# A change to a kernel

A Trainium2 kernel in Tile for eight cores. Each change is traced through the code before it is run; then its result is given, and at the end why.

## The inputs

From the reference program:

~~~python
D_MODEL = 1024
BATCH = 1
SEQ = 2048
DEPTH = 1
MIX_WIDTH = D_MODEL
SB_WIDTH = D_MODEL // 2
SB_HEADS = 8
SB_HEAD_DIM = SB_WIDTH // SB_HEADS
POOL_WIDTH = MIX_WIDTH - SB_WIDTH
POOL_WINDOWS = (2, 4, 8, 16)
POOL_GROUPS = len(POOL_WINDOWS)
POOL_GROUP_DIM = POOL_WIDTH // POOL_GROUPS
IN_WIDTH = 3 * SB_WIDTH + POOL_WIDTH
D_FF = -(-8 * D_MODEL // (3 * 256)) * 256
Q_BLOCK = 128
N_MOD = 6
EPS = 1e-6
kernel_name = "hybrid_stickbreak_pool_block"
_drawn_inputs = setup_float32
def setup_float32(seed: int = 0) -> dict:
    key = jax.random.key(0)
    ks = jax.random.split(key, 16)
    f32 = jnp.float32
    def nrm(k, shape, fan_in):
        return jax.random.normal(k, shape, f32) * fan_in ** -0.5
    def gain(k):
        return 1.0 + 0.05 * jax.random.normal(k, (DEPTH, D_MODEL), f32)
    return {
        "x": jax.random.normal(ks[0], (BATCH, SEQ, D_MODEL), f32),
        "c": jax.random.normal(ks[1], (BATCH, D_MODEL), f32),
        "w_cond": nrm(ks[2], (DEPTH, D_MODEL, N_MOD * D_MODEL), D_MODEL),
        "b_cond": 0.01 * jax.random.normal(ks[3], (DEPTH, N_MOD * D_MODEL), f32),
        "g_mix_pre": gain(ks[4]),
        "g_mix_post": gain(ks[5]),
        "w_in": nrm(ks[6], (DEPTH, D_MODEL, IN_WIDTH), D_MODEL),
        "w_pool": nrm(ks[7], (DEPTH, POOL_GROUPS, POOL_GROUP_DIM, POOL_GROUP_DIM), POOL_GROUP_DIM),
        "pool_scale": 1.0 + 0.1 * jax.random.normal(ks[8], (DEPTH, POOL_WIDTH), f32),
        "w_out": nrm(ks[9], (DEPTH, MIX_WIDTH, D_MODEL), MIX_WIDTH),
        "g_ffn_pre": gain(ks[10]),
        "g_ffn_post": gain(ks[11]),
        "w_gate": nrm(ks[12], (DEPTH, D_MODEL, D_FF), D_MODEL),
        "w_up": nrm(ks[13], (DEPTH, D_MODEL, D_FF), D_MODEL),
        "w_down": nrm(ks[14], (DEPTH, D_FF, D_MODEL), D_FF),
    }
def setup_float32(seed=0):
    import zlib
    import numpy as np
    out = dict(_drawn_inputs(seed))
    spreads = {}
    factors = {'b_cond': 3.724}
    for name, (base, spread) in spreads.items():
        noise = np.random.default_rng([zlib.crc32(name.encode()), seed]).standard_normal(out[name].shape)
        drawn = base * np.exp(spread * noise) if base else spread * noise
        out[name] = __import__('jax').numpy.asarray(drawn.astype(out[name].dtype))
    for name, factor in factors.items():
        out[name] = (out[name] * factor).astype(out[name].dtype)
    return out
def setup_inputs():
    return {k: jnp.asarray(v).astype(jnp.bfloat16) for k, v in setup_float32(0).items()}
~~~

## The kernel

This version passes the check below.

~~~python
import numpy as np
import ml_dtypes
from concourse import mybir
import concourse.bass as bass
from concourse.masks import make_identity
from concourse.libnrt import PhysicalAddress, get_dma_mask_from_physical, logical_to_physical_core_id
A = mybir.AluOpType
F = mybir.ActivationFunctionType
AX = mybir.AxisListType
BF = mybir.dt.bfloat16
F32 = mybir.dt.float32
EPS = 1e-6
WINS = (2, 4, 8, 16)
NFF = 22
NKT = 8
def input_shard_spec():
    eight = ("core_a", "core_b", "hbm")
    return {"w_cond": (None, eight, None), "c": (None, eight)}
def _bands():
    main = np.zeros((8, 2, 128, 4, 128), np.float32)
    halo = np.zeros((8, 3, 128, 4, 128), np.float32)
    j = np.arange(128)
    for r in range(8):
        for c in range(2):
            t = c * 1024 + r * 128 + j
            for g, win in enumerate(WINS):
                cnt = np.minimum(t + 1, win).astype(np.float32)
                for i in range(128):
                    main[r, c, i, g] = np.where((i <= j) & (i > j - win), 1.0 / cnt, 0.0) - (i == j)
                for p in range(16):
                    row = np.where(p - 16 > j - win, 1.0 / cnt, 0.0)
                    if r > 0:
                        halo[r, c, (r - 1) * 16 + p, g] = row
                    elif c == 1:
                        halo[r, 2, 7 * 16 + p, g] = row
    t = np.concatenate([main, halo], axis=1).transpose(0, 2, 1, 3, 4).reshape(1024, 5 * 512)
    return np.ascontiguousarray(t.astype(ml_dtypes.bfloat16))
def kernel(tc, ins, outs):
    with tc.manual_schedule(engines={mybir.EngineType.PE, mybir.EngineType.Activation, mybir.EngineType.DVE, mybir.EngineType.Pool, mybir.EngineType.SP}):
        _body(tc, ins, outs)
def _body(tc, ins, outs):
    nc = tc.nc
    G = [list(range(8))]
    out = outs[0]
    x = ins["x"]
    w_in = ins["w_in"]
    bands_d = nc.inline_tensor(_bands(), name="bands")
    A2A = dict(rearrange="R p S f -> S p R f")
    AG = dict(repeat="R p f -> S p R f")
    HAL = dict(repeat="R p f -> S (R p) f")
    def coll(dsts, srcs, pats):
        with tc.collective(replica_groups=G, shared_outs=dsts, sems=1) as cc:
            yield
            n = 0
            for d, src, pat in zip(dsts, srcs, pats):
                n += cc.remote_dma_broadcast_einops(d, src, remote_sem=cc.sems[0], **pat)
            cc.wait_inc(cc.sems[0], n, acquire=dsts)
        yield
    with tc.sbuf_pool(name="sb", bufs=1) as sb, tc.psum_pool(name="ps", bufs=1) as ps:
        def pd():
            return ps.tile([128, 512], F32, name="d", bufs=2)
        def pg():
            return ps.tile([128, 512], F32, name="g", bufs=2)
        def pz():
            return ps.tile([128, 512], F32, name="z", bufs=2)
        def pt():
            return ps.tile([128, 512], BF, name="t", bufs=1)
        def pat():
            return ps.tile([128, 512], BF, name="avb", tag="av", bufs=1)
        def pa():
            return ps.tile([128, 512], F32, name="av", tag="av", bufs=1)
        regA = sb.tile([128, 22528], BF, name="regA")
        win_t = regA[:, 0:16384].rearrange("p (k f) -> p k f", k=8)
        wc_t = regA[:, 16384:22528]
        wup = regA[:].rearrange("p (k f) -> p k f", k=8)
        wgate_t = sb.tile([128, 22528], BF, name="wgate")
        wgate = wgate_t[:].rearrange("p (k f) -> p k f", k=8)
        wout = sb.tile([128, 8, 1024], BF, name="wout")
        wpool = sb.tile([128, 4, 128], BF, name="wpool")
        xs = sb.tile([128, 2, 1024], BF, name="xs")
        band = sb.tile([128, 5, 4, 128], BF, name="band", tag="bx", bufs=1)
        ident = sb.tile([128, 128], BF, name="ident")
        onesb = sb.tile([128, 128], BF, name="onesb")
        onesf = sb.tile([128, 1], F32, name="onesf")
        nhalf = sb.tile([128, 1], F32, name="nhalf")
        maskb = sb.tile([128, 128], BF, name="maskb")
        ccol = sb.tile([128, 1], BF, name="ccol")
        vrow = sb.tile([128, 128], BF, name="vrow")
        vcol = sb.tile([128, 128], F32, name="vcol")
        rcvs = sb.tile([128, 3072], BF, name="rcvs")
        rcv = [rcvs[:, c * 1536:(c + 1) * 1536].rearrange("p (r f) -> p r f", r=8) for c in range(2)]
        kk = sb.tile([128, 2048], BF, name="kk")
        us = [sb.tile([128, 512], BF, name=f"us{c}") for c in range(2)]
        hal = [sb.tile([128, 512], BF, name=f"hal{c}") for c in range(2)]
        jk = sb.tile([128, 512], BF, name="jk")
        mods = sb.tile([128, 48], F32, name="mods")
        acol = sb.tile([128, 2, 8], F32, name="acol")
        sc = sb.tile([128, 1], BF, name="sc")
        sg0 = sb.tile([128, 1], F32, name="sg0")
        nc.vector.memset(nhalf[:], -0.5)
        nc.scalar.activation(sg0[:], nhalf[:], F.Sigmoid)
        nc.vector.memset(onesb[:], 1.0)
        nc.vector.memset(onesf[:], 1.0)
        nc.vector.memset(vrow[:], 0.0)
        nc.vector.memset(us[0][:], 0.0)
        make_identity(nc, ident[:])
        wrm = pd()
        def warm(n):
            for _ in range(n):
                nc.tensor.matmul(wrm[:], lhsT=onesb[:], rhs=us[0][:], start=True, stop=True)
        warm(10)
        nc.sync.dma_start(out=ccol[:], in_=ins["c"][0, :].rearrange("(p o) -> p o", o=1))
        nc.sync.dma_start(out=wc_t[:, 0:1024], in_=ins["w_cond"][0, :, 0:1024])
        nc.sync.dma_start(out=wc_t[:, 1024:2048], in_=ins["w_cond"][0, :, 1024:2048])
        pid = nc.sync.partition_id()
        nc.sync.dma_start(out=xs[:, 0], in_=x[0, bass.ds(pid * 128, 128), :])
        nc.scalar.dma_start(out=vrow[0:48, :], in_=ins["b_cond"][0, :].rearrange("(r f) -> r f", f=128))
        for i, n in enumerate(("g_mix_pre", "g_mix_post", "g_ffn_pre", "g_ffn_post")):
            nc.scalar.dma_start(out=vrow[48 + 8 * i:56 + 8 * i, :], in_=ins[n][0, :].rearrange("(r f) -> r f", f=128))
        nc.scalar.dma_start(out=vrow[80:84, :], in_=ins["pool_scale"][0, :].rearrange("(r f) -> r f", f=128))
        def load_win(k):
            nc.sync.dma_start(out=win_t[:, k, 0:1536], in_=w_in[0, k * 128:(k + 1) * 128, 0:1536])
        load_win(0)
        def ms_tile():
            return sb.tile([128, 1], F32, name="ms", bufs=4)
        def rstd_a(ms):
            t = sb.tile([128, 1], F32, name="rt", bufs=2)
            if len(ms) == 1:
                nc.vector.tensor_scalar(t[:], ms[0], EPS, None, A.add)
            else:
                nc.vector.tensor_scalar(t[:], ms[0], ms[1], EPS, A.add, A.add)
            return t
        def rstd_b(t):
            r = sb.tile([128, 1], F32, name="rr", bufs=2)
            nc.gpsimd.tensor_tensor(r[:], t[:], nhalf[:], A.pow)
            return r
        def transp8(src_bf, alt=False):
            tps = [ps.tile([128, 512], BF, name="db", tag="d", bufs=2) for _ in range(2)] if alt else [pt(), pat()]
            for k in range(8):
                nc.tensor.transpose(tps[k // 4][:, (k % 4) * 128:(k % 4 + 1) * 128], src_bf[:, k * 128:(k + 1) * 128], ident[:])
            return tps
        def evac_mod(tps, a, sh):
            hT = sb.tile([128, 8, 128], BF, name="hT", bufs=2)
            for k in range(4):
                nc.scalar.activation(hT[:, k], tps[0][:, k * 128:(k + 1) * 128], F.Identity, bias=sh[:, k:k + 1], scale=a[:, k:k + 1])
                j = k + 4
                nc.vector.tensor_scalar(hT[:, j], tps[1][:, k * 128:(k + 1) * 128], a[:, j:j + 1], sh[:, j:j + 1], A.mult, A.add)
            return hT
        nc.scalar.activation(sg0[:], ccol[:], F.Sigmoid)
        nc.vector.tensor_tensor(sc[:], ccol[:], sg0[:], A.mult)
        def mod_mm(lo, hi, tile):
            for j in range(lo, hi):
                nc.tensor.matmul(tile[:, j - lo:j - lo + 1], lhsT=wc_t[:, j * 128:(j + 1) * 128], rhs=sc[:], start=True, stop=True)
        def mod_fin(lo, hi, mg):
            nc.vector.tensor_reduce(mods[:, lo:hi], mg[:].rearrange("p r f -> p f r"), AX.X, A.add)
            nc.vector.tensor_tensor(mods[:, lo:hi], mods[:, lo:hi], vcol[:, lo:hi], A.add)
        pm = pa()
        mod_mm(0, 16, pm)
        warm(4)
        msa = sb.tile([128, 16], F32, name="msa")
        mga = sb.tile([128, 8, 16], F32, name="mga")
        nc.vector.tensor_copy(msa[:], pm[:, 0:16])
        nc.vector.tensor_copy(win_t[:, 1, 0:1], msa[:, 0:1])
        load_win(1)
        nc.sync.dma_start(out=xs[:, 1], in_=x[0, bass.ds(pid * 128 + 1024, 128), :])
        for k in range(2, 8):
            load_win(k)
        def load_u(k):
            nc.sync.dma_start(out=win_t[:, k, 1536:2048], in_=w_in[0, k * 128:(k + 1) * 128, 1536:2048])
        for k in range(8):
            load_u(k)
        xns = []
        def x_chain(c):
            ms = [ms_tile(), ms_tile()]
            for h in range(2):
                nc.scalar.activation(jk[:], xs[:, c, h * 512:(h + 1) * 512], F.Square, scale=1.0 / 32, accum_out=ms[h][:])
            r = rstd_b(rstd_a([ms[0][:], ms[1][:]]))
            xn = sb.tile([128, 1024], BF, name="xn", bufs=1)
            nc.vector.tensor_scalar(xn[:], xs[:, c], r[:], None, A.mult)
            xns.append(xn)
        g0 = coll([mga[:]], [msa[:]], [AG])
        next(g0)
        next(g0)
        x_chain(0)
        for _ in g0:
            pass
        e1src = [[None], [None]]
        e1 = [coll([rcv[c][:]], e1src[c], [A2A]) for c in range(2)]
        next(e1[0])
        vtb = ps.tile([128, 512], BF, name="vtb", tag="g", bufs=2)
        nc.tensor.transpose(vtb[:, 0:128], vrow[:], ident[:])
        nc.vector.tensor_copy(vcol[:], vtb[:, 0:128])
        tp0 = transp8(xns[0])
        warm(3)
        mod_fin(0, 16, mga)
        nc.vector.scalar_tensor_tensor(acol[:, 0], mods[:, 8:16], 1.0, vcol[:, 48:56], A.add, A.mult)
        hT0 = evac_mod(tp0, acol[:, 0], mods[:, 0:8])
        x_chain(1)
        nc.gpsimd.memset(maskb[:], 0.0)
        nc.gpsimd.affine_select(maskb[:], maskb[:], [[-1, 128]], A.is_gt, -1e30, base=0, channel_multiplier=1)
        nc.gpsimd.memset(kk[64:128, :], 0.0)
        NM = 3
        mbuf = [sb.tile([128, 513], F32, name=f"m{i}") for i in range(NM)]
        pbuf = [sb.tile([128, 513], F32, name=f"P{i}") for i in range(4)]
        for i in range(NM):
            nc.vector.memset(mbuf[i][:, 512:513], 1.0)
        def proj_units(c, hT, mk):
            qp, kp = mk(), mk()
            vp = pg()
            for k in range(8):
                for h in range(8):
                    t = (qp, kp)[h // 4]
                    nc.tensor.matmul(t[:, (h % 4) * 128:(h % 4 + 1) * 128], lhsT=win_t[:, k, h * 128:(h + 1) * 128],
                                     rhs=hT[:, k], start=(k == 0 and h % 4 == 0), stop=(k == 7), skip_group_check=True)
                nc.tensor.matmul(vp[:], lhsT=hT[:, k], rhs=win_t[:, k, 1024:1536], start=(k == 0), stop=(k == 7))
                yield
            snd = sb.tile([128, 2048], BF, name="snd", tag="scr", bufs=1)[:, 0:1536].rearrange("p (h f) -> p h f", h=8)
            sv = snd.rearrange("p (a b) f -> p b a f", b=2)
            for b in range(2):
                nc.scalar.copy(sv[0:64, b, :, 0:128], qp[64 * b:64 * b + 64, :].rearrange("p (a t) -> p a t", a=4))
                nc.vector.tensor_copy(sv[64:128, b, :, 0:128], kp[64 * b:64 * b + 64, :].rearrange("p (a t) -> p a t", a=4))
            nc.scalar.copy(snd[:, :, 128:192], vp[:].rearrange("p (h f) -> p h f", h=8))
            if c == 0:
                nc.vector.memset(wc_t[:, 2048:2049], 0.0)
            e1src[c][0] = snd
            if c == 1:
                yield
            for _ in e1[c]:
                pass
            yield
        def copy_k(c):
            nc.vector.tensor_copy(kk[0:64, c * 1024:(c + 1) * 1024].rearrange("p (r t) -> p r t", r=8), rcv[c][64:128, :, 0:128])
        def u_units(c, hT):
            up = pg()
            for k in range(8):
                nc.tensor.matmul(up[:], lhsT=hT[:, k], rhs=win_t[:, k, 1536:2048], start=(k == 0), stop=(k == 7))
                if k % 2 == 1:
                    yield
            nc.scalar.copy(us[c][:], up[:])
            yield
        gg = []
        msb = sb.tile([128, 32], F32, name="msb")
        mgb = sb.tile([128, 8, 32], F32, name="mgb")
        xb = coll([mgb[:], hal[0][:]], [msb[:], us[0][112:128, :]], [AG, HAL])
        yb = coll([hal[1][:]], [us[1][112:128, :]], [HAL])
        def mods_b1():
            pm = pg()
            mod_mm(16, 48, pm)
            yield
            nc.scalar.copy(msb[:], pm[:, 0:32])
            yield
        def mods_b2():
            mod_fin(16, 48, mgb)
            nc.vector.scalar_tensor_tensor(acol[:, 1], mods[:, 32:40], 1.0, vcol[:, 64:72], A.add, A.mult)
            gcs = []
            for i, (mo, go) in enumerate(((16, 56), (40, 72))):
                gc = sb.tile([128, 8], BF, name=f"gc{i}")
                nc.vector.tensor_tensor(gc[:], mods[:, mo:mo + 8], vcol[:, go:go + 8], A.mult)
                gcs.append(gc)
            yield
            for i in range(2):
                g = sb.tile([128, 1024], BF, name=f"gg{i}")
                for h in range(2):
                    gp = pg()
                    for j in range(4):
                        k = h * 4 + j
                        nc.tensor.matmul(gp[:, j * 128:(j + 1) * 128], lhsT=gcs[i][:, k:k + 1].to_broadcast([128, 128]), rhs=ident[:], start=True, stop=True, skip_group_check=True)
                    nc.scalar.copy(g[:, h * 512:(h + 1) * 512], gp[:])
                    if h == 0:
                        yield
                gg.append(g)
                yield
        pieces = []
        for tb in range(16):
            L = (tb + 1) * 128
            top = (L - 1) // 512
            for j in range(top, -1, -1):
                lo, hi = j * 512, min(j * 512 + 512, L)
                pieces.append(dict(tb=tb, lo=lo, n=hi - lo, diag=hi == L, first=j == top, last=j == 0))
        NC0 = sum(p["tb"] < 8 for p in pieces)
        NP = len(pieces)
        avt = {}
        def att_z(q):
            p = pieces[q]
            tb, lo, n = p["tb"], p["lo"], p["n"]
            z = pd() if q < 4 else pz()
            nc.tensor.matmul(z[:, 0:n], lhsT=rcv[tb // 8][:, tb % 8, 0:128], rhs=kk[:, lo:lo + n], start=True, stop=not p["diag"], skip_group_check=True)
            if p["diag"]:
                nc.tensor.matmul(z[:, n - 128:n], lhsT=ident[:], rhs=maskb[:], start=False, stop=True, skip_group_check=True)
            nc.scalar.activation(mbuf[q % NM][:, 512 - n:512], z[:, 0:n], F.Sigmoid, scale=-0.125)
        def att_scan(q):
            p = pieces[q]
            n = p["n"]
            m = mbuf[q % NM]
            P = pbuf[q % 4]
            o = 512 - n
            nc.vector.tensor_tensor_scan(P[:, o:513][:, ::-1], m[:, o:513][:, ::-1], onesf[:].to_broadcast([128, n + 1]),
                                         1.0 if p["first"] else pieces[q - 1]["carry"], A.mult, A.mult)
            p["carry"] = P[:, o:o + 1]
        def att_sub(q):
            p = pieces[q]
            n = p["n"]
            P = pbuf[q % 4]
            o = 512 - n
            p["w"] = w = sb.tile([128, 512], BF, name="w", bufs=5)
            eng = nc.gpsimd
            eng.tensor_tensor(w[:, 0:n], P[:, o + 1:513], P[:, o:512], A.subtract)
        def att_T(q):
            p = pieces[q]
            n = p["n"]
            if q % 2 == 0:
                tp = pt()
            else:
                tag = "g" if q < 20 else "d"
                tp = ps.tile([128, 512], BF, name="tq", tag=tag, bufs=2)
            for b in range(n // 128):
                nc.tensor.transpose(tp[:, b * 128:(b + 1) * 128], p["w"][:, b * 128:(b + 1) * 128], ident[:])
            p["wT"] = wT = sb.tile([128, 512], BF, name="wT", bufs=3)
            nc.scalar.copy(wT[:, 0:n], tp[:, 0:n])
        def att_av(q):
            p = pieces[q]
            tb, lo, n = p["tb"], p["lo"], p["n"]
            c, i = tb // 8, tb % 8
            if c not in avt:
                avt[c] = pa()
            for b in range(n // 128):
                sblk = lo // 128 + b
                nc.tensor.matmul(avt[c][:, i * 64:(i + 1) * 64], lhsT=p["wT"][:, b * 128:(b + 1) * 128],
                                 rhs=rcv[sblk // 8][:, sblk % 8, 128:192],
                                 start=(p["first"] and b == 0), stop=(p["last"] and b == n // 128 - 1), skip_group_check=True)
        LT, LA = 5, 6
        snd2s = {}
        rcv2s = [sb.tile([128, 8, 64], BF, name=f"rcv2{c}") for c in range(2)]
        e2src = [[None], [None]]
        e2 = [coll([rcv2s[c][:]], e2src[c], [A2A]) for c in range(2)]
        def att_done(c):
            snd2s[c] = sb.tile([128, 8, 64], BF, name="snd2", bufs=1)
            nc.scalar.copy(snd2s[c][:].rearrange("p i f -> p (i f)"), avt[c][:])
            e2src[c][0] = snd2s[c][:]
            for _ in e2[c]:
                pass
        def att_steps():
            fast = (NC0 - 1, NP - 1)
            Ts, avs = {}, {}
            for q in range(NP):
                e = 1 if q in fast else 0
                Ts.setdefault(q + LT - e, []).append(q)
                avs.setdefault(q + LA - e, []).append(q)
            for s in range(NP + LA - 1):
                if s < NP:
                    att_z(s)
                if 0 <= s - 2 < NP:
                    att_scan(s - 2)
                if 0 <= s - 3 < NP:
                    att_sub(s - 3)
                yield s, 0
                for q in avs.get(s, ()):
                    att_av(q)
                    if q in fast:
                        att_done(fast.index(q))
                for q in Ts.get(s, ()):
                    att_T(q)
                yield s, 1
        def pool_units(c, mixT):
            pp = pg()
            for g in range(4):
                gs = slice(g * 128, (g + 1) * 128)
                nc.tensor.matmul(pp[:, gs], lhsT=us[c][:, gs], rhs=band[:, c, g], start=True, stop=False, skip_group_check=True)
                if c == 0:
                    nc.tensor.matmul(pp[:, gs], lhsT=hal[0][:, gs], rhs=band[:, 2, g], start=False, stop=True, skip_group_check=True)
                else:
                    nc.tensor.matmul(pp[:, gs], lhsT=hal[1][:, gs], rhs=band[:, 3, g], start=False, stop=False, skip_group_check=True)
                    nc.tensor.matmul(pp[:, gs], lhsT=hal[0][:, gs], rhs=band[:, 4, g], start=False, stop=True, skip_group_check=True)
            pl = sb.tile([128, 512], BF, name="pl", bufs=1)
            nc.scalar.copy(pl[:], pp[:])
            yield
            py = pg()
            for g in range(4):
                gs = slice(g * 128, (g + 1) * 128)
                nc.tensor.matmul(py[:, gs], lhsT=wpool[:, g], rhs=pl[:, gs], start=True, stop=True, skip_group_check=True)
            for g in range(4):
                gs = slice(g * 128, (g + 1) * 128)
                nc.scalar.activation(mixT[:, 4 + g], py[:, gs], F.Copy, scale=vcol[:, 80 + g:81 + g])
            yield
        res = {}
        mixTs = [sb.tile([128, 8, 128], BF, name=f"mixT{c}") for c in range(2)]
        def mixer_units(c):
            mixT = mixTs[c]
            mx = [pd(), pd()] if c == 0 else [pz(), pz()]
            def mm(ks):
                for k in ks:
                    for h in range(2):
                        nc.tensor.matmul(mx[h][:], lhsT=mixT[:, k], rhs=wout[:, k, h * 512:(h + 1) * 512],
                                         start=(k == 4), stop=(k == 3))
            for k in (4, 5, 6, 7):
                mm((k,))
                yield
            rcv2 = rcv2s[c]
            tp = pt()
            for k in range(4):
                nc.tensor.transpose(tp[:, k * 128:(k + 1) * 128], rcv2[:, 2 * k:2 * k + 2, :].rearrange("p a f -> p (a f)"), ident[:])
            nc.scalar.copy(mixT[:, 0:4].rearrange("p k t -> p (k t)"), tp[:, 0:512])
            yield
            mm((0, 1))
            yield
            mm((2, 3))
            x1 = sb.tile([128, 1024], F32, name="x10") if c == 0 else sb.tile([128, 1280], F32, name="x11", tag="bx", bufs=1)[:, 0:1024]
            ms = [ms_tile(), ms_tile()]
            for h in range(2):
                hs = slice(h * 512, (h + 1) * 512)
                g = 1 - h
                nc.scalar.activation(jk[:], mx[g][:], F.Square, scale=1.0 / 32, accum_out=ms[g][:])
                nc.vector.tensor_tensor(x1[:, hs], mx[h][:], gg[0][:, hs], A.mult)
            r = rstd_b(rstd_a([ms[0][:], ms[1][:]]))
            yield
            ms2 = [ms_tile(), ms_tile()]
            for h in range(2):
                hs = slice(h * 512, (h + 1) * 512)
                nc.vector.scalar_tensor_tensor(x1[:, hs], x1[:, hs], r[:], xs[:, c, hs], A.mult, A.add)
                nc.scalar.activation(jk[:], x1[:, hs], F.Square, scale=1.0 / 32, accum_out=ms2[h][:])
            r2 = rstd_b(rstd_a([ms2[0][:], ms2[1][:]]))
            yield
            xn = sb.tile([128, 1024], BF, name="xn", bufs=1)
            for h in range(2):
                hs = slice(h * 512, (h + 1) * 512)
                nc.scalar.activation(xn[:, hs], x1[:, hs], F.Copy, scale=r2[:])
            yield
            res[c] = (x1, xn)
            yield
        def ffn_units(c):
            x1, xn = res[c]
            h2T = evac_mod(transp8(xn, alt=(c == 0)), acol[:, 1], mods[:, 24:32])
            if c == 1:
                nc.scalar.activation(sg0[:], nhalf[:], F.Silu)
            yield
            if c == 0:
                hff = sb.tile([128, NFF, 128], BF, name="hff")
            else:
                hff = rcvs[:, 0:NFF * 128].rearrange("p (f t) -> p f t", f=NFF)
            for j in range(NFF // 2):
                gu = pg()
                for k in range(8):
                    for q in range(4):
                        W = wgate if q < 2 else wup
                        f = (2 * j + q % 2) * 128
                        nc.tensor.matmul(gu[:, q * 128:(q + 1) * 128], lhsT=W[:, k, f:f + 128], rhs=h2T[:, k],
                                         start=(k == 0 and q == 0), stop=(k == 7), skip_group_check=True)
                    if k % 2 == 1 and k < 7:
                        yield
                sg = sb.tile([128, 256], F32, name="sg", bufs=2)
                if c == 0:
                    nc.scalar.activation(sg[:], gu[:, 0:256], F.Sigmoid)
                    nc.vector.tensor_tensor(sg[:], sg[:], gu[:, 0:256], A.mult)
                else:
                    nc.scalar.activation(sg[:], gu[:, 0:256], F.Silu)
                nc.vector.tensor_tensor(hff[:, 2 * j:2 * j + 2].rearrange("p a t -> p (a t)"), sg[:], gu[:, 256:512], A.mult)
                yield
            gu_done[0] = 1
            dn = [pd(), pd()]
            for f in range(NFF):
                wd = wd_tiles.pop(0)
                for h in range(2):
                    nc.tensor.matmul(dn[h][:], lhsT=hff[:, f], rhs=wd[:, h * 512:(h + 1) * 512],
                                     start=(f == 0), stop=(f == NFF - 1))
                yield
            scr = sb.tile([128, 1024], F32, name="scr", tag="scr", bufs=1)
            ms = [ms_tile(), ms_tile()]
            for h in range(2):
                g = 1 - h
                nc.scalar.activation(jk[:], dn[g][:], F.Square, scale=1.0 / 32, accum_out=ms[g][:])
                nc.vector.tensor_tensor(scr[:, h * 512:(h + 1) * 512], dn[h][:], gg[1][:, h * 512:(h + 1) * 512], A.mult)
            r = rstd_b(rstd_a([ms[0][:], ms[1][:]]))
            yield
            for q in range(4):
                qs = slice(q * 256, (q + 1) * 256)
                nc.vector.scalar_tensor_tensor(xs[:, c, qs], scr[:, qs], r[:], x1[:, qs], A.mult, A.add)
            yield
        gat0 = tc.dram_tile([1024, 1024], BF, name="gat0")
        def gather(c):
            np_ = 1 if c == 0 else 4
            if c == 0:
                dsts = [gat0[:]]
                dst = lambda i, r: gat0[r * 128:(r + 1) * 128, :]
            else:
                ga = wgate_t[:, 0:8192].rearrange("p (i r f) -> p i r f", i=4, r=8)
                dsts = [ga[:, i] for i in range(4)]
                dst = lambda i, r: ga[:, i, r]
            w = 1024 // np_
            with tc.collective(replica_groups=G, shared_outs=dsts, sems=np_ + 1) as cc:
                yield
                if c == 0:
                    passed = cc.remote_sem_update_broadcast(cc.sems[1]).ins
                for arm in tc.SwitchCoreId([mybir.EngineType.Pool], n=128):
                    rank = arm.logical % 8
                    base = arm.logical - rank
                    phys = [logical_to_physical_core_id(base + r, arm.node_id_4, trn_type="TRN2") for r in range(8)]
                    masks = [get_dma_mask_from_physical(p, phys[0]) for p in phys]
                    to = PhysicalAddress.from_phys(phys[0], node_id=arm.node_id_4)
                    for i in range(np_):
                        cc.remote_dma(dst(i, rank), xs[:, c, i * w:(i + 1) * w], remote_sem=cc.sems[i], pid=to.pnc, routing_id=to.rid, dma_engine_mask=masks[rank])
                    if rank == 0:
                        for i in range(np_):
                            cc.wait_inc(cc.sems[i], sum(m.bit_count() for m in masks), acquire=[dsts[i]])
                if c == 0:
                    cc.wait_inc(cc.sems[1], passed.remote_sem_inc(), acquire=dsts)
            if c == 0:
                with tc.If(pid == 0):
                    for h in range(4):
                        nc.sync.dma_start(out=out[0, h * 256:(h + 1) * 256, :], in_=gat0[h * 256:(h + 1) * 256, :])
            else:
                for i in range(4):
                    eng = nc.scalar if i % 2 else nc.sync
                    eng.dma_start(out=out[0, 1024:2048, i * w:(i + 1) * w].rearrange("(r p) f -> p r f", p=128), in_=ga[:, i])
            yield
        def take(g, n=1):
            v = None
            for _ in range(n):
                try:
                    v = next(g)
                except StopIteration:
                    return "end"
            return v
        def drain(g):
            while take(g) != "end":
                pass
        p0 = proj_units(0, hT0, pd)
        take(p0, 2)
        hT1 = evac_mod(transp8(xns[1]), acol[:, 0], mods[:, 0:8])
        p1 = proj_units(1, hT1, pz)
        take(p0, 3)
        take(p1)
        take(p0, 2)
        take(p1)
        take(p0)
        take(p0)
        next(e1[1])
        take(p1, 4)
        for lo in range(2048, 6144, 352):
            hi = min(lo + 352, 6144)
            nc.sync.dma_start(out=wc_t[:, lo:hi], in_=ins["w_cond"][0, :, lo:hi])
        for q in range(5):
            nc.sync.dma_start(out=band[:, q].rearrange("p g f -> p (g f)"), in_=bands_d[bass.ds(pid * 128, 128), q * 512:(q + 1) * 512])
        nc.sync.dma_start(out=wpool[:], in_=ins["w_pool"][0].rearrange("g k d -> k g d"))
        for k in range(8):
            for lo, hi in ((0, 352), (352, 704), (704, 1024)):
                nc.sync.dma_start(out=wout[:, k, lo:hi], in_=ins["w_out"][0, k * 128:(k + 1) * 128, lo:hi])
        drain(p0)
        copy_k(0)
        wd_tiles = []
        gu_done = [0]
        def ffn_loads(W, nm):
            for lo in range(0, 2816, 352):
                    kn = 1 if nm == "w_gate" and lo < 2112 else 2
                    for k in range(0, 8, kn):
                        nc.sync.dma_start(out=W[:, k:k + kn, lo:lo + 352],
                                          in_=ins[nm][0, k * 128:(k + kn) * 128, lo:lo + 352].rearrange("(k p) f -> p k f", p=128))
        def down_loads(c, fs=range(NFF)):
            for f in fs:
                if c == 1 and f < 8:
                    wd = wout[:, f]
                else:
                    wdt = sb.tile([128, 1024], BF, name="wd", bufs=9)
                    wd = wdt[:]
                nc.sync.dma_start(out=wd, in_=ins["w_down"][0, f * 128:(f + 1) * 128, :])
                wd_tiles.append(wd)
        u0, u1 = u_units(0, hT0), u_units(1, hT1)
        b1 = mods_b1()
        m0 = mixer_units(0)
        mb = mods_b2()
        m1 = mixer_units(1)
        pu0, pu1 = pool_units(0, mixTs[0]), pool_units(1, mixTs[1])
        f0 = ffn_units(0)
        ev = {
            (0, 1): lambda: take(p1),
            (1, 1): lambda: take(p1),
            (2, 1): lambda: (take(p1), take(u0, 2)),
            (3, 1): lambda: take(u0, 2),
            (4, 1): lambda: (drain(p1), take(b1)),
            (5, 1): lambda: (drain(u0), take(b1)),
            (7, 1): lambda: next(xb),
            (9, 1): lambda: (drain(xb), ffn_loads(wgate, "w_gate")),
            (10, 1): lambda: copy_k(1),
            (14, 1): lambda: next(e2[0]),
            (16, 1): lambda: (take(pu0), take(mb)),
            (17, 0): lambda: drain(pu0),
            (18, 0): lambda: take(m0),
            (18, 1): lambda: (take(m0), take(mb)),
            (19, 0): lambda: (take(m0), take(mb)),
            (19, 1): lambda: take(m0),
            (20, 0): lambda: take(m0),
            (20, 1): lambda: take(m0),
            (21, 0): lambda: take(m0),
            (21, 1): lambda: take(u1, 2),
            (22, 0): lambda: take(m0),
            (22, 1): lambda: take(u1, 2),
            (23, 0): lambda: drain(m0),
            (23, 1): lambda: (drain(u1), ffn_loads(wup, "w_up"), down_loads(0)),
            (24, 0): lambda: take(f0),
            (26, 1): lambda: next(yb),
            (27, 1): lambda: drain(yb),
            (34, 1): lambda: take(mb),
            (35, 1): lambda: drain(mb),
            (36, 0): lambda: take(pu1),
            (37, 0): lambda: drain(pu1),
            (NP - 1, 1): lambda: next(e2[1]),
            (NP + 2, 0): lambda: take(m1),
            (NP + 2, 1): lambda: take(m1),
            (NP + 3, 0): lambda: take(m1),
            (NP + 3, 1): lambda: take(m1),
        }
        for key in att_steps():
            if key in ev:
                ev[key]()
            if key > (24, 0):
                take(f0)
        take(f0, 5)
        for n in (2, 2, 2, 2, 2):
            take(m1)
            take(f0, n)
        while take(m1) != "end":
            take(f0, 1)
        down_loads(1, range(17))
        while gu_done[0] == 0:
            take(f0)
        f1 = ffn_units(1)
        while True:
            take(f1)
            if take(f0) == "end":
                break
        g0 = gather(0)
        take(g0)
        take(f1, 3)
        drain(g0)
        down_loads(1, range(17, NFF))
        gu_done[0] = 0
        take(f1, 2)
        g1 = gather(1)
        while gu_done[0] == 0:
            take(f1)
        take(f1, 3)
        take(g1)
        drain(f1)
        drain(g1)
~~~

## The check

Each version is built for the chip and then run in the instruction-level simulator with its race detector on. The run must end, and the outputs must be finite and agree with the reference within bounds. A version can fail by a data race, a semaphore race, a deadlock, NaN or inf, wrong values, a read of memory that it has not written, or a refusal by the build. The simulator fills memory that was never written with NaN and refuses most reads of bytes that still belong to an earlier tile. Tile gives a tile its slot at its first write; tiles of one tag take their slots in the order in which the code first writes them, while other ready work may be reordered; a deadlock over slots is found when the kernel is built.

## Change 1, to the kernel above

~~~diff
--- before.py
+++ after.py
@@ -230,6 +230,10 @@
             yield
         def copy_k(c):
             nc.vector.tensor_copy(kk[0:64, c * 1024:(c + 1) * 1024].rearrange("p (r t) -> p r t", r=8), rcv[c][64:128, :, 0:128])
+        def fill(n):
+            for _ in range(n):
+                wt = pg()
+                nc.tensor.matmul(wt[:], lhsT=onesb[:], rhs=wout[:, 0, 0:512], start=True, stop=True)
         def u_units(c, hT):
             up = pg()
             for k in range(8):
@@ -308,7 +312,7 @@
         def att_T(q):
             p = pieces[q]
             n = p["n"]
-            if q % 2 == 0:
+            if q % 2 == 0 or q < 5:
                 tp = pt()
             else:
                 tag = "g" if q < 20 else "d"
@@ -328,7 +332,7 @@
                 nc.tensor.matmul(avt[c][:, i * 64:(i + 1) * 64], lhsT=p["wT"][:, b * 128:(b + 1) * 128],
                                  rhs=rcv[sblk // 8][:, sblk % 8, 128:192],
                                  start=(p["first"] and b == 0), stop=(p["last"] and b == n // 128 - 1), skip_group_check=True)
-        LT, LA = 5, 6
+        LT, LA = 4, 5
         snd2s = {}
         rcv2s = [sb.tile([128, 8, 64], BF, name=f"rcv2{c}") for c in range(2)]
         e2src = [[None], [None]]
@@ -396,14 +400,12 @@
                 mm((k,))
                 yield
             rcv2 = rcv2s[c]
-            tp = pt()
+            tp = ps.tile([128, 512], BF, name="tr", tag="g", bufs=2) if c == 0 else pt()
             for k in range(4):
                 nc.tensor.transpose(tp[:, k * 128:(k + 1) * 128], rcv2[:, 2 * k:2 * k + 2, :].rearrange("p a f -> p (a f)"), ident[:])
             nc.scalar.copy(mixT[:, 0:4].rearrange("p k t -> p (k t)"), tp[:, 0:512])
             yield
-            mm((0, 1))
-            yield
-            mm((2, 3))
+            mm((0, 1, 2, 3))
             x1 = sb.tile([128, 1024], F32, name="x10") if c == 0 else sb.tile([128, 1280], F32, name="x11", tag="bx", bufs=1)[:, 0:1024]
             ms = [ms_tile(), ms_tile()]
             for h in range(2):
@@ -423,7 +425,10 @@
             xn = sb.tile([128, 1024], BF, name="xn", bufs=1)
             for h in range(2):
                 hs = slice(h * 512, (h + 1) * 512)
-                nc.scalar.activation(xn[:, hs], x1[:, hs], F.Copy, scale=r2[:])
+                if h == 0:
+                    nc.scalar.activation(xn[:, hs], x1[:, hs], F.Copy, scale=r2[:])
+                else:
+                    nc.vector.tensor_scalar(xn[:, hs], x1[:, hs], r2[:], None, A.mult)
             yield
             res[c] = (x1, xn)
             yield
@@ -580,22 +585,21 @@
             (7, 1): lambda: next(xb),
             (9, 1): lambda: (drain(xb), ffn_loads(wgate, "w_gate")),
             (10, 1): lambda: copy_k(1),
-            (14, 1): lambda: next(e2[0]),
-            (16, 1): lambda: (take(pu0), take(mb)),
-            (17, 0): lambda: drain(pu0),
-            (18, 0): lambda: take(m0),
-            (18, 1): lambda: (take(m0), take(mb)),
-            (19, 0): lambda: (take(m0), take(mb)),
+            (13, 1): lambda: next(e2[0]),
+            (15, 1): lambda: (take(pu0), take(mb)),
+            (16, 0): lambda: drain(pu0),
+            (17, 0): lambda: take(m0),
+            (17, 1): lambda: (take(m0), take(mb)),
+            (18, 0): lambda: (take(m0), take(mb)),
+            (18, 1): lambda: take(m0),
+            (19, 0): lambda: take(m0),
             (19, 1): lambda: take(m0),
-            (20, 0): lambda: take(m0),
-            (20, 1): lambda: take(m0),
-            (21, 0): lambda: take(m0),
-            (21, 1): lambda: take(u1, 2),
-            (22, 0): lambda: take(m0),
-            (22, 1): lambda: take(u1, 2),
-            (23, 0): lambda: drain(m0),
-            (23, 1): lambda: (drain(u1), ffn_loads(wup, "w_up"), down_loads(0)),
-            (24, 0): lambda: take(f0),
+            (20, 0): lambda: (take(m0), take(u1)),
+            (21, 0): lambda: (take(m0), take(u1, 2)),
+            (21, 1): lambda: fill(1),
+            (22, 0): lambda: (drain(m0), take(u1), fill(1)),
+            (22, 1): lambda: (drain(u1), ffn_loads(wup, "w_up"), down_loads(0)),
+            (23, 0): lambda: take(f0),
             (26, 1): lambda: next(yb),
             (27, 1): lambda: drain(yb),
             (34, 1): lambda: take(mb),
@@ -611,7 +615,7 @@
         for key in att_steps():
             if key in ev:
                 ev[key]()
-            if key > (24, 0):
+            if key > (23, 0):
                 take(f0)
         take(f0, 5)
         for n in (2, 2, 2, 2, 2):
~~~

### Trace

1. The hunks, in order.
 - New `fill(n)`: a `pg()` tile `wt` (tag "g", 2 banks), one matmul of `onesb` and `wout[:, 0, 0:512]`, never read.
 - `att_T`: pieces 1 and 3 move from tag "g" to tag "t".
 - `LT, LA` become 4, 5, so T(q) is at step q+4 and av(q) at q+5, each one earlier for the fast pieces 11 and 39.
 - `mixer_units`: the c == 0 transpose tile moves from "t" to "g"; the `mm` of k = 0..3 merge, so one yield fewer.
 - `xn`: the second half moves from ACT to DVE.
 - Event table: e2, pool, m0, u1, loads and the start of f0 move earlier; two fills are added.
 - The threshold for `take(f0)` becomes `key > (23, 0)`.

2. Fill operands. `wout` is loaded in full by the `for lo, hi in ((0, 352), (352, 704), (704, 1024))` loop before `att_steps`, and `onesb` is memset at the start. Both are BF, the output is 512 fp32 columns, exactly one 2 KiB bank, which is the limit the Trainium skill's PSUM page gives. The rewrite of `wout` by `down_loads(1, ...)` comes much later and is an ordinary tracked write after read. Nothing reads `wt`. Its slot is free after its matmul. Operands close.

3. Piece counts. 4·1 + 4·2 + 4·3 + 4·4 = 40, so NP = 40 and NC0 = 12. `range(NP + LA - 1)` gives s = 0..43. Last av: q = 39 at 39+5-1 = 43 and q = 38 at 43, both in range. The event (NP+3, 1) = (43, 1) still exists, so all four `take(m1)` happen.

4. Is w written before T reads it? `att_sub(q)` is written at s = q+3, before `yield s, 0`. T(q) is at q+4; fast T(11) is at 14, the same step as its sub, but after that yield. P and m lifetimes depend on scan and sub steps, which are unchanged. With `wT` at 3 slots, step 14 makes wT(10) and wT(11) after av(9); av(10) and av(11) are both at 15. No more than three live. Closes.

5. Early g slots. u0's `up` opens at (2,1) and its copy comes at (5,1); `mods_b1` opens `pm` at (4,1) and copies at (5,1). Between these, both "g" banks are held. T(1) now falls at s = 5, before the (5,1) event. On "g" it would sit ahead of u0's drain and stop. The line `if q % 2 == 0 or q < 5:` sends it to `pt()`. T(3) at 7 also uses "t"; T(5) at s = 9 uses "g" with both free. The single t bank goes through T, copy, T, copy in program order. The `pat` use of tag "av" by hT1 was evacuated before av(0) at s = 5. Closes.

6. Pool blocked by a collective wait? p1 has had six takes before the loop, 7 at (0,1), 8 at (1,1), 9 at (2,1) (send copies), and `drain(p1)` at (4,1) sends and waits. PE at s = 5 needs sub(1), written at s = 4, ahead of that wait. The source copies of `snd` are at (2,1), ahead of every T. So each core reaches its send without needing anything behind its own wait. For `xb`, msb and us[0] are copied at (5,1), after T(0) and T(1), whose subs precede the wait at (4,1); its own wait is at (9,1). Closes.

7. e2[0]. `next(e2[0])` at (13,1), then `att_done(0)` at s = 15 after av(11), because `fast.index(11)` is 0. Before, 14 and 16. The entry still precedes the remainder, and the earlier collective `xb` was drained at (9,1). For chunk 1, entry is at (39,1) and done at s = 43; m1's first four takes, (42,0) to (43,1), only do k = 4..7, and the transposes of `rcv2s[1]` are the fifth take, after the loop. Closes.

8. m0 by hand. Yields: four mm, transpose, mm + statistics, x1, xn, res: nine. Takes: (17,0), (17,1), (18,0), (18,1) give k = 4..7; (19,0) transposes; (19,1) mm and statistics; (20,0) x1; (21,0) xn; (22,0) drain sets `res[0]`. `f0` first runs at (23,0) and finds it. `pu0` is drained at (16,0), before k = 4 reads mixT. `gg[0]` is appended by the third `take(mb)` at (18,0), before (19,1) reads it. The group starts at k == 4 and stops at k == 3, still in that order. Closes.

9. Late g slots: does fill lock against the open `up` of u1? u1 opens at (20,0) (k 0,1), two more at (21,0), the last pair at (22,0), the copy at (22,1). In between: T(17) at s = 21, `wt` at (21,1), `wt` at (22,0). Live at one time: `up` plus one short tile, two banks. If slots rotated strictly, the first `wt` would claim `up`'s bank and lock. Is that the rule? In the passing version f0 begins at (24,0), gu for j = 5 spans (34,1) to (36,0); inside it come gp at (35,1) and pp at (36,0), before gu's last matmuls. Two short tiles inside one open tile pass there, and the language's scheduler takes slots from a free pool. So the same bank is used over by T(17), wt, wt. At (22,0) the order is drain(m0), take(u1), fill, so the second `wt` also needs only the bank beside `up`. Closes.

10. Other g users: pp at (15,1), py at (16,0), gp at (17,1) and (18,0), `tr` at (19,0) copied at once, T(13), T(15) at 17, 19, T(19) at 23 before gu opens at (23,1). Shifted f0: j = 5 is (33,1) to (35,0) with gp at (34,1); gp at (35,1) precedes j = 6, which holds pp (36,0) and py (37,0) inside. Each short tile is copied by ACT before the next. Closes.

11. d slots. mx of m0 uses both d banks from (17,0) to (19,1). f0's `alt` transposes take them at (23,0) and are evacuated there. T(21) is first at s = 25. T(39) at 42. f0 reaches `dn` at take 46; the loop ends with take 42 at (43,1). No overlap. Closes.

12. xn on two engines. `tensor_scalar` with a [128,1] F32 pointer and F32 input in SBUF, BF output, is the form `x_chain` already uses. r2's slot ("rr", 2) is kept until this read. The two halves are disjoint, and f0 reads both later under tracked dependences. Closes.

13. u1 and loads. At (22,1), `drain(u1)` precedes `ffn_loads(wup, ...)`, which overwrites `win_t`; all eight u1 matmuls are written by then. us[1] is copied there, and `yb` enters at (26,1).

14. Tail. m1's five takes after the loop bring it to nine and set `res[1]`; the next returns "end", so f0 gets 42+5+10 = 57 takes instead of 58. f0 then has 13 joint turns with f1 instead of 12; f1 is at 18 after the following takes, far from its 46th, so `gu_done[0] = 0` still precedes f1's setting. `wd_tiles` holds 22 plus 17, popped in order: f0's remaining ones first. Closes.

15. Weighing. No access loses its producer, and the collective order is unchanged. The riskiest new access is the `wt` matmul in `fill` beside the open `up`; it closes because `drain(u1)` needs only the bank it already holds and T(17)'s copy frees the other. The T(1) danger is met by `q < 5`. A pass is forecast, with slot assignment the remaining uncertainty.

Verdict before the run: it passes the check (chance of passing: 87 in 100).

### Result

The version passed the check.

## Why change 1 passed

A near version deadlocked:

~~~text
concourse.bass_interp.DeadlockException: Deadlock detected!
Tile tq_595 (needed by I-596, InstMatmult from kernel.py::321) is waiting for a slot of tag 'g' of pool 'ps' (bufs=2); all of that tag's slots are held by g_525, g_554.
If the tiles on a line above must be live at the same time, raise bufs= for their tag or give some of them another tag.
Core 0, ins I-597, InstMatmult from kernel.py::321 deadlocked waiting for instruction I-596, InstMatmult from kernel.py::321 to start in instruction I-597
Core 0, ins I-599, InstTensorCopy from kernel.py::323 deadlocked waiting for instruction I-597, InstMatmult from kernel.py::321 to complete in instruction I-599
[cut]
~~~

From that version to this one:

~~~diff
--- before.py
+++ after.py
@@ -313,5 +313,5 @@
             p = pieces[q]
             n = p["n"]
-            if q % 2 == 0:
+            if q % 2 == 0 or q < 5:
                 tp = pt()
             else:
~~~

The easiest break is T(1). With `LT, LA = 4, 5` it is written at step 5, before the (5,1) event. By then u0's `up` (opened at (2,1)) and `pm` of `mods_b1` (opened at (4,1)) hold both banks of tag "g". All eight `up` matmuls are written by (3,1). Only the ACT copies that end the two tiles remain, `nc.scalar.copy(us[c][:], up[:])` and `nc.scalar.copy(msb[:], pm[:, 0:32])`, and both are written at (5,1).

The near version sends T(1) to "g". The message shows `tq_595` waiting there, with every slot held by g_525 and g_554, likely `up` and `pm`. I-597 waits for I-596, and I-599, likely T(1)'s `nc.scalar.copy(wT[:, 0:n], tp[:, 0:n])`, waits for I-597. Two transposes fit piece 1, n = 256. Under `tc.manual_schedule` the freeing copies stand behind that ACT copy, which closes the cycle; the message's tail is cut.

`if q % 2 == 0 or q < 5:` puts T(1) on "t", where T(0)'s copy comes first. At `LT = 5` T(1) came at step 6, after (5,1), which protected the original. The rule, from code and message: a tile cannot wait for a slot whose release is queued behind its own reader.

On a chip. No chip run of this version is shown, and a pass in the simulator leaves that open.

The trace in hindsight. The forecast was right. Step 5 decided it: both "g" banks are held until (5,1), and T(1) would stop there. It names u0's drain but not that the blocking is on ACT's queue, since `up`'s matmuls were already written by (3,1).

Step 14 is false in "`wd_tiles` holds 22 plus 17": f0 starts popping at take 46 and has had 57 takes, so twelve are gone and 10 plus 17 remain. Its conclusion on order stands.

Step 12 is false in saying that `x_chain` already uses an F32 input: there `tensor_scalar` reads `xs`, a BF tile, while the new line reads `x1`, which is F32. The new form was accepted all the same.

Step 6 treats the collective waits as holding Pool; `cc.wait_inc` itself, as called here, holds no engine.

The result settles step 9's doubt: the fills beside the open `up` found slots. Whether T(3), at step 7, also needs "t" is not run.

To carry over. When a pipeline lag is shortened under a fixed engine order, list for each moved tile which tiles of its tag are still open, and check that the instructions that free them are not queued behind the moved tile's own reader.
